# A change to a kernel

A Trainium2 kernel in Tile. Each change is traced through the code before it is run; then its result is given, and at the end why.

## The inputs

From the reference program:

~~~python
D_MODEL = 2048
BATCH = 1
SEQ = 256
DEPTH = 1
HEAD_DIM = 128
A_Q_HEADS = 8
A_KV_HEADS = 2
A_GROUP = A_Q_HEADS // A_KV_HEADS
A_HALF_WINDOW = 128
A_BLOCK = 128
B_PATTERNS = ((128, 1), (512, 4), (2048, 16))
B_N_GROUPS = len(B_PATTERNS)
B_HEADS_PER_GROUP = 4
B_HEADS = B_N_GROUPS * B_HEADS_PER_GROUP
B_BLOCK = 64
N_BUCKETS = 32
MAX_DISTANCE = 1024
N_BIAS_HEADS = A_Q_HEADS + B_HEADS
A_Q_W = A_Q_HEADS * HEAD_DIM
A_KV_W = A_KV_HEADS * HEAD_DIM
B_W = B_HEADS * HEAD_DIM
B_OUT_W = B_HEADS_PER_GROUP * HEAD_DIM
IN_PROJ_W = A_Q_W + 2 * A_KV_W + 3 * B_W + 2 * D_MODEL
D_FF = 11 * D_MODEL // 4
CONV_WIDTH = 3
PLE_DIM = 256
RMS_EPS = 1e-6
NEG_INF = -1e30
kernel_name = "hybrid_gated_window_dilated_encoder"
_drawn_inputs = setup_inputs
def setup_inputs(seed: int = 0) -> dict:
    key = jax.random.key(seed)
    ks = jax.random.split(key, 20)
    f32 = jnp.float32
    def nrm(k, shape, scale):
        return jax.random.normal(k, shape, f32) * scale
    def gain(k, shape):
        return 1.0 + 0.05 * jax.random.normal(k, shape, f32)
    return {
        "x": nrm(ks[0], (BATCH, SEQ, D_MODEL), 1.0),
        "p": nrm(ks[1], (DEPTH, BATCH, SEQ, PLE_DIM), 1.0),
        "rel_bias_table": nrm(ks[2], (N_BUCKETS, N_BIAS_HEADS), 0.5),
        "attn_norm": gain(ks[3], (DEPTH, D_MODEL)),
        "w_in": nrm(ks[4], (DEPTH, D_MODEL, IN_PROJ_W), D_MODEL ** -0.5),
        "sink_a": nrm(ks[5], (DEPTH, A_Q_HEADS), 0.5),
        "w_branch_a": nrm(ks[6], (DEPTH, A_Q_W, D_MODEL), A_Q_W ** -0.5),
        "w_branch_b": nrm(ks[7], (DEPTH, B_OUT_W, D_MODEL), B_OUT_W ** -0.5),
        "w_out": nrm(ks[8], (DEPTH, D_MODEL, D_MODEL), D_MODEL ** -0.5),
        "ffn_norm": gain(ks[9], (DEPTH, D_MODEL)),
        "w_ffn_gate": nrm(ks[10], (DEPTH, D_MODEL, D_FF), D_MODEL ** -0.5),
        "w_ffn_up": nrm(ks[11], (DEPTH, D_MODEL, D_FF), D_MODEL ** -0.5),
        "conv_w": nrm(ks[12], (DEPTH, CONV_WIDTH, D_FF), CONV_WIDTH ** -0.5),
        "conv_b": nrm(ks[13], (DEPTH, D_FF), 0.02),
        "w_ffn_down": nrm(ks[14], (DEPTH, D_FF, D_MODEL), D_FF ** -0.5),
        "ple_norm": gain(ks[15], (DEPTH, D_MODEL)),
        "w_ple_gate": nrm(ks[16], (DEPTH, D_MODEL, D_MODEL), D_MODEL ** -0.5),
        "w_ple_proj": nrm(ks[17], (DEPTH, PLE_DIM, D_MODEL), PLE_DIM ** -0.5),
        "final_norm": gain(ks[18], (D_MODEL,)),
    }
def setup_inputs(seed=0):
    import zlib
    import numpy as np
    out = dict(_drawn_inputs(seed))
    spreads = {}
    factors = {'attn_norm': 6.223, 'sink_a': 8.0, 'conv_b': 25.226, 'ple_norm': 54.928, 'ffn_norm': 6.725}
    for name, (base, spread) in spreads.items():
        noise = np.random.default_rng([zlib.crc32(name.encode()), seed]).standard_normal(out[name].shape)
        drawn = base * np.exp(spread * noise) if base else spread * noise
        out[name] = __import__('jax').numpy.asarray(drawn.astype(out[name].dtype))
    for name, factor in factors.items():
        out[name] = (out[name] * factor).astype(out[name].dtype)
    return out
~~~

## The kernel

This version passes the check below. Parts that the changes do not touch are left out, as marked.

~~~python
import math
from contextlib import ExitStack
import numpy as np
import concourse.bass as bass
import concourse.tile as tile
from concourse import mybir
from concourse._compat import with_exitstack
F32 = mybir.dt.float32
FR = mybir.dt.float32r
AF = mybir.ActivationFunctionType
ALU = mybir.AluOpType
AX = mybir.AxisListType
P = 128
T = 256
D = 2048
KC = D // P
HD = 128
QH, KVH = 8, 2
GRP = QH // KVH
HALF_A = 128
PATTERNS = ((128, 1), (512, 4), (2048, 16))
NG, HG = 3, 4
BH = NG * HG
NH = QH + BH
NBUCK = 32
MAXD = 1024
FF = 11 * D // 4
FC = FF // P
FHALF = FC // 2
EPS = 1e-6
NEG = -1e30
SCALE = HD ** -0.5
PIECE = 16
SUB = 8
AW = 3 * P
BW = T + 1
HALVES = [slice(t * P, (t + 1) * P) for t in range(2)]
TWINS = [slice(t, T, 2) for t in range(2)]
GELU_C = math.sqrt(2.0 / math.pi)
QA, KA, VA = 0, 8, 10
QB, KB, VB = 12, 24, 36
GA, GB = 48, 64
def _bucket(rel):
    half = NBUCK // 2
    exact = half // 2
    n = np.abs(rel)
    side = np.where(rel > 0, half, 0)
    nf = np.maximum(n, 1).astype(np.float64)
    large = exact + (np.log(nf / exact) / math.log(MAXD / exact) * (half - exact)).astype(np.int64)
    return side + np.where(n < exact, n, np.minimum(large, half - 1))
def _plan():
    def project(kind, i, n):
        jobs.append((kind, i, n))
    jobs = []
    for g in range(KVH):
        project("k", g, KA + g)
    for h in range(FIRST - KVH):
        project("q", h, QA + h)
    jobs.append(("v", (0, 1), (VA, VA + 1)))
    for h in range(FIRST - KVH, QH):
        project("q", h, QA + h)
    for j in range(HG):
        if j == 0:
            jobs.append(("v", tuple(KVH + i for i in range(HG)), tuple(VB + i for i in range(HG))))
        for g in range(NG):
            project("k", KVH + g * HG + j, KB + g * HG + j)
        if j % 2 == 0:
            far = [g * HG + j + i for i in range(2) for g in range(1, NG)]
            jobs.append(("v", tuple(KVH + i for i in far), tuple(VB + i for i in far)))
        for g in range(NG):
            project("q", QH + g * HG + j, QB + g * HG + j)
    return jobs
FIRST = 7
START = FIRST + 1
WARM = 11
JOINT = 4
LAG = 2
JOINED = 2
WIDE = 2 * T
_JOBS = _plan()
NA = len(_JOBS)
ALT = "SsSsSsSs"
DOWN = "SsSsSsSsSss"
FIRST_GATES = "ssssSsSs"
def _ffn(half):
    jobs = []
    for f in range(FHALF + LAG):
        if f < FHALF:
            jobs.append(("g", half * FHALF + f))
        if f >= LAG:
            jobs.append(("u", half * FHALF + f - LAG))
    return jobs
def _pieces():
    pieces, stages = [], {}
    def blocks(stage, items):
        stages[stage] = range(len(pieces), len(pieces) + len(items) // PIECE)
        for i in range(0, len(items), PIECE):
            pieces.append(("f", items[i:i + PIECE]))
    def quads(stage, n0, n1, pattern, k0=0):
        stages[stage] = range(len(pieces), len(pieces) + len(pattern))
        for i, c in enumerate(pattern):
            a, b = k0 + 2 * i, k0 + 2 * i + 1
            pieces.append((c, [(n0, a), (n1, a), (n1, b), (n0, b)]))
    def wide(stage, n, chunks):
        stages[stage] = range(len(pieces), len(pieces) + chunks // 4)
        for k in range(0, chunks, 4):
            pieces.append(("w", [(n, k + i) for i in range(4)]))
    a = [("w_in", k, j[2]) for k in range(KC) for j in _JOBS[:FIRST]]
    for _, _, n in _JOBS[FIRST:]:
        a += [("w_in", k, c) for k in range(KC) for c in (n if isinstance(n, tuple) else (n,))]
    blocks("A", a)
    for j in range(4):
        quads("B%d" % j, ("w_in", GA * P + j * WIDE), ("w_in", GB * P + j * WIDE), ALT if j else FIRST_GATES)
        wide("ba%d" % j, ("w_branch_a", j * WIDE), QH)
        wide("bb%d" % j, ("w_branch_b", j * WIDE), HG)
    for s in range(2):
        quads("D%d" % s, ("w_out", 2 * s * WIDE), ("w_out", (2 * s + 1) * WIDE), ALT)
    for half in range(2):
        names = {"g": "w_ffn_gate", "u": "w_ffn_up"}
        jobs = [(names[kind], f) for kind, f in _ffn(half)]
        joint = 0 if half else JOINT
        e = [(name, k, f) for k in range(KC) for name, f in jobs[:joint]]
        e += [(name, k, f) for name, f in jobs[joint:] for k in range(KC)]
        blocks("E%d" % half, e)
        for s in range(2):
            quads("F%d%d" % (half, s), ("w_ffn_down", 2 * s * WIDE), ("w_ffn_down", (2 * s + 1) * WIDE),
                  DOWN, half * FHALF)
    for s in range(2):
        stages["pp%d" % s] = [len(pieces)]
        n0, n1 = ("w_ple_proj", 2 * s * WIDE), ("w_ple_proj", (2 * s + 1) * WIDE)
        pieces.append(("s", [(n0, 0), (n1, 0), (n1, 1), (n0, 1)]))
    quads("G0", ("w_ple_gate", 0), ("w_ple_gate", WIDE), ALT)
    for s in (2, 3):
        wide("G%d" % s, ("w_ple_gate", s * WIDE), KC)
    return pieces, stages
_PIECES, _STAGES = _pieces()
_NPIECES = len(_PIECES)
def _unit_list():
    units, of = [], []
    for p, (kind, _) in enumerate(_PIECES):
        if p == 0:
            cuts = [("n", a * P, b * P) for a, b in ((0, 3), (3, 7), (7, 11), (11, PIECE))]
        elif kind == "S":
            cuts = [("n", 0, WIDE), ("n", 2 * WIDE, 4 * WIDE), ("T13", 0, 2 * WIDE), ("T24", 2 * WIDE, 4 * WIDE)]
        else:
            cuts = [("n", 0, 2 * WIDE), ("n", 2 * WIDE, 4 * WIDE)]
        of.append(list(range(len(units), len(units) + len(cuts))))
        units += [(p, *cut) for cut in cuts]
    return units, of
_UNITS, _UNITS_OF = _unit_list()
_FBLOCKS = [(u, o) for p, (kind, _) in enumerate(_PIECES) if kind == "f" for u in _UNITS_OF[p]
            for o in range((_UNITS[u][3] - _UNITS[u][2]) // P)]
_LAST_OF = {u: o for u, o in _FBLOCKS}
_EARLY = [0] + list(np.cumsum([_LAST_OF[u] + 1 for u in range(40)]))
RINGS = {"u": 6, "v": 2}
@with_exitstack
def _encoder(ctx: ExitStack, tc, xt, pt, xrow, cols, gainrow, table, onehot, mask, ident_in, wts, out):
    nc = tc.nc
    const = ctx.enter_context(tc.tile_pool(name="const", bufs=1))
    wpool = ctx.enter_context(tc.tile_pool(name="wpool", bufs=1))
    big = ctx.enter_context(tc.tile_pool(name="big", bufs=1))
    dram = ctx.enter_context(tc.tile_pool(name="dram", bufs=1, space=bass.MemoryType.DRAM))
    ps = ctx.enter_context(tc.tile_pool(name="ps", bufs=1, space=bass.MemoryType.PSUM))
    sc = ctx.enter_context(tc.tile_pool(name="sc", bufs=2))
    BANK = {"M2": 0, "M3": 1, "M4": 2, "M1": 3, "M7": 4, "M5": 5, "M6": 6, "P22": 7}
    RING = {"acc": (0, 1, 2), "sp": (3, 4), "pt": (5, 6), "misc": (7,), "e": (0, 1, 2, 3, 5, 6, 4)}
    turns = {"acc": 1}
    def bank(which, *shape):
        if which in RING:
            n = turns.get(which, 0)
            turns[which] = n + 1
            which = RING[which][n % len(RING[which])]
        else:
            which = BANK[which]
        return ps.tile(list(shape) or [P, 2 * T], F32, name="bank", tag="b%d" % which, bufs=1)
    flat = big.tile([P, KC + KC * T], F32, name="x", tag="R1")
    x = flat[:, KC:].rearrange("p (k t) -> p k t", t=T)
    cl = const.tile([P, 3 * KC + 4 * FC + QH], F32, name="cl")
    nc.scalar.dma_start(flat[:, :KC + T], xt[:, :KC + T])
    ident = const.tile([P, P], F32, name="ident")
    ones = const.tile([P, P], F32, name="ones")
    nc.vector.memset(ones, 1.0)
    mhalf = const.tile([P, 4], F32, name="mhalf")
    nc.vector.memset(mhalf, -0.5)
    warm = const.tile([P, 4], F32, name="warm")
    nc.scalar.activation(warm, mhalf, AF.Tanh)
    idle = bank("misc", P, P)
    for _ in range(WARM):
        nc.tensor.matmul(idle, ones, ones, start=True, stop=True)
    def gain(i, n):
        n += (i - 1) * KC
        return cl[:, n:n + 1] if i else flat[:, KC + n:KC + n + 1]
    def tap(i, f):
        return cl[:, 3 * KC + i * FC + f:3 * KC + i * FC + f + 1]
    sinks = cl[:, 3 * KC + 4 * FC:]
    raws, made = {}, {}
    state = {"raw": 0, "unit": 0, "at": 0, "early": True,
             "u": RINGS["u"], "v": RINGS["v"]}
    def load(r, a=0, b=PIECE):
        if a == 0:
            raws[r] = wpool.tile([P, PIECE * P], F32, name="raw", bufs=3)
        nc.sync.dma_start(raws[r][:, a * P:b * P], wts[r][:, a * P:b * P])
        state["raw"] = r + 1
    def produce():
        u = state["unit"]
        p, kind, a, b = _UNITS[u]
        while state["raw"] < min(p + 3, _NPIECES):
            load(state["raw"])
        raw = raws[p]
        ring = "u" if kind == "n" else "v"
        if kind == "T13":
            q = [raw[:, i * WIDE:(i + 1) * WIDE] for i in range(4)]
            nc.vector.tensor_tensor(raw[:, :2 * WIDE], raw[:, WIDE:3 * WIDE], raw[:, :2 * WIDE], op=ALU.subtract)
            nc.vector.tensor_tensor(q[2], q[2], q[0], op=ALU.subtract)
            nc.vector.tensor_tensor(q[3], q[3], q[2], op=ALU.subtract)
        src = raw[:, a:b]
        pool = wpool if ring == "u" else held["tok"]
        hi = pool.tile([P, b - a], FR, name=ring + "h", bufs=RINGS[ring])
        lo = pool.tile([P, b - a], FR, name=ring + "l", bufs=RINGS[ring])
        nc.scalar.activation(hi, src, AF.Copy)
        nc.vector.tensor_tensor(lo, src, hi.bitcast(F32), op=ALU.subtract)
        made[u] = (hi, lo)
        state["unit"] = u + 1
        state[ring] -= 1
    def pump():
        while not state["early"] and state["unit"] < len(_UNITS):
            p, kind = _UNITS[state["unit"]][:2]
            if state["u" if kind == "n" else "v"] <= 0 or kind != "n" and "tok" not in held:
                break
            produce()
    def weights(u):
        while state["unit"] <= u:
            produce()
        return made[u]
    def drop(u):
        del made[u]
        state["u" if _UNITS[u][1] == "n" else "v"] += 1
        pump()
    def block(acc, m, first, last):
        u, o = _FBLOCKS[state["at"]]
        hi, lo = weights(u)
        w = slice(o * P, (o + 1) * P)
        nc.tensor.matmul(acc, hi[:, w], m, start=first, stop=False, skip_group_check=True)
        nc.tensor.matmul(acc[:, T:], lo[:, w], m[:, :T], start=False, stop=last, skip_group_check=True)
        state["at"] += 1
        if o == _LAST_OF[u]:
            drop(u)
    def unit_blocks(i, todo):
        ends, ks = [], []
        for _ in range(JOINED):
            u = _FBLOCKS[state["at"] + len(ends)][0]
            for o in range(_LAST_OF[u] + 1):
                acc, k, m, first, last = next(todo)
                if not ks:
                    run_due(i, k)
                ks.append(k)
                nc.tensor.matmul(acc, weights(u)[0][:, o * P:(o + 1) * P], m,
                                 start=first, stop=False, skip_group_check=True)
                ends.append((acc, m, last, u, o))
        early = [k for k in ks if k % KC <= 10]
        for k in early:
            run_due(i, k)
        for acc, m, last, u, o in ends:
            nc.tensor.matmul(acc[:, T:], weights(u)[1][:, o * P:(o + 1) * P], m[:, :T],
                             start=False, stop=last, skip_group_check=True)
            if o == _LAST_OF[u]:
                drop(u)
        state["at"] += len(ends)
        for k in ks:
            run_due(i, k)
    def products(i, moving, n, accs):
        def todo():
            for k in range(n):
                for acc in accs:
                    yield acc, k, moving(k), k == 0, k == n - 1
        blocks, end = todo(), state["at"] + n * len(accs)
        while state["at"] < end:
            unit_blocks(i, blocks)
        assert next(blocks, None) is None
    def product(i, moving, n, ring):
        acc = bank(ring)
        products(i, moving, n, [acc])
        return acc
    def value_product(i, paired, n):
        accs = [bank("acc") for _ in range(2)]
        per = SUB // n
        for k0 in range(0, KC, per):
            u, o = _FBLOCKS[state["at"]]
            assert o == 0 and _LAST_OF[u] == SUB - 1
            for t, acc in enumerate(accs):
                tokens = (TWINS if paired else HALVES)[t]
                for k in range(k0, k0 + per):
                    if t == 0:
                        run_due(i, k)
                    hi, lo = (w[:, (k - k0) * n * P:(k - k0 + 1) * n * P] for w in weights(u))
                    xh, xl = (hs[:, k, c:c + T][:, tokens] for c in (0, T))
                    nc.tensor.matmul(acc[:, :n * P], xh, hi, start=(k == 0), stop=False)
                    nc.tensor.matmul(acc[:, :n * P], xh, lo, start=False, stop=False)
                    nc.tensor.matmul(acc[:, :n * P], xl, hi, start=False, stop=(k == KC - 1))
            state["at"] += SUB
            drop(u)
        return accs
    def thirds(acc, stationary, w, first, last):
        (sh, sl), (wh, wl) = stationary, w
        nc.tensor.matmul(acc, sh, wh, start=first, stop=False)
        nc.tensor.matmul(acc, sh, wl, start=False, stop=False)
        nc.tensor.matmul(acc, sl, wh, start=False, stop=last)
    def part(m, t):
        return [m[:, c + t * P:c + (t + 1) * P] for c in (0, T)]
    def quad_stage(stage, moving, combos=None, tags=("M2", "M3", "M4", "P22")):
# ... lines 311 to 313 left out
        def acc(name):
            if name not in accs:
                accs[name] = bank(name)
                return accs[name], True
            return accs[name], False
        for p in pieces:
            kind = _PIECES[p][0]
            for name in (list(tags) * 2 if kind == "s" else ["M1", "M7", "M5", "M6", "M2", "M3", "M4"]):
                left[name] = left.get(name, 0) + 1
        def put(name, stationary, w):
            a, first = acc(name)
            left[name] -= 1
            thirds(a, stationary, w, first, left[name] == 0)
        def cut(u, i):
            return [w[:, i * WIDE:(i + 1) * WIDE] for w in weights(u)]
        for i, p in enumerate(pieces):
            kind = _PIECES[p][0]
            us = _UNITS_OF[p]
            a, b = moving(2 * i), moving(2 * i + 1)
            if kind == "s":
                for g in range(8):
                    run_due(stage, i, g)
                    t, n, c = g // 4, g // 2 % 2, g % 2
                    w = cut(us[c], n if c == 0 else 1 - n)
                    put(tags[2 * t + n], part((a, b)[c], t), w)
                drop(us[0])
                drop(us[1])
            else:
                s = combos(i)
                sums = [(s[:, 0, e], s[:, 1, e]) for e in range(4)]
                for g, (name, stationary, u, c, gone) in enumerate((
                        ("M1", part(a, 0), 0, 0, 0), ("M7", sums[2], 2, 1, None), ("M5", sums[0], 2, 0, 2),
                        ("M6", sums[1], 3, 0, None), ("M2", part(b, 0), 1, 1, None), ("M3", sums[3], 1, 0, 1),
                        ("M4", part(b, 1), 3, 1, 3))):
                    run_due(stage, i, g)
                    put(name, stationary, cut(us[u], c))
                    if gone is not None:
                        drop(us[gone])
        return accs
    def wide_stage(stage, moving, names, joint=1):
        pieces = list(_STAGES[stage])
        accs = [bank(name) for name in names]
        alone = len(pieces) - joint
        for i, span in [(i, 1) for i in range(alone)] + [(alone, joint)]:
            g = 0
            for t in range(2):
                for c in range(4 * span):
                    run_due(stage, i, g)
                    g += 1
                    u = _UNITS_OF[pieces[i + c // 4]][c % 4 // 2]
                    w = [h[:, c % 2 * WIDE:(c % 2 + 1) * WIDE] for h in weights(u)]
                    k = 4 * i + c
                    thirds(accs[t], part(moving(k), t), w, k == 0, k == 4 * len(pieces) - 1)
                    if t and c % 2:
                        drop(u)
        return accs
    keep = tc.keep_in_program_order
    def gather(acc, scale=1.0, u=None, keep=lambda ins: ins):
        t = sc.tile([P, T], F32, name="t")
        keep(nc.scalar.activation(t, acc[:, T:], AF.Copy, scale=scale))
        if u is None:
            u = sc.tile([P, T], F32, name="u")
        if scale == 1.0:
            nc.vector.tensor_tensor(u, acc[:, :T], t, op=ALU.add)
        else:
            nc.vector.scalar_tensor_tensor(u, acc[:, :T], scale, t, op0=ALU.mult, op1=ALU.add)
        return u
    def halves(dst, src):
        nc.scalar.activation(dst[:, :T], src, AF.Copy)
        nc.vector.tensor_tensor(dst[:, T:], src, dst[:, :T].bitcast(F32), op=ALU.subtract)
    def gained(dst, src, g):
        nc.scalar.activation(dst[:, :T], src, AF.Copy, scale=g)
        nc.vector.scalar_tensor_tensor(dst[:, T:], src, g, dst[:, :T].bitcast(F32),
                                       op0=ALU.mult, op1=ALU.subtract)
    def sums(total, columns):
        s = bank("misc", P, len(columns))
        for c, tokens in enumerate(columns):
            keep(nc.tensor.matmul(s[:, c:c + 1], total[:, tokens], ones[:, :1], start=True, stop=True))
        return s
    def root(s, n):
        v = sc.tile([P, n], F32, name="rv")
        nc.vector.tensor_scalar(v, s, 1.0 / D, EPS, op0=ALU.mult, op1=ALU.add)
        r = sc.tile([P, n], F32, name="rr", bufs=4)
        nc.gpsimd.tensor_tensor(r, v, mhalf[:, :n], op=ALU.pow)
        return r
    def diagonal(r):
        dg = sc.tile([P, T], F32, name="rdg", bufs=1)
        for t in range(2):
            nc.vector.tensor_scalar(dg[:, t * P:(t + 1) * P], ident, r[:, t:t + 1], None, op0=ALU.mult)
        return dg
    def spread(key, dg):
        b = bank("misc", P, T)
        nc.tensor.matmul(b, ones, dg, start=True, stop=True)
        rt[key] = sc.tile([P, T], F32, name="rms", bufs=1)
        nc.scalar.activation(rt[key], b, AF.Copy)
    def rms(i, total, key, columns=HALVES):
        def ask():
            rc[key] = root(sums(total, columns), len(columns))
            dg = diagonal(rc[key])
            at(i[1], spread, key, dg)
        at(i[0], ask)
    due, rt, rc, held = {}, {}, {}, {}
    def at(i, f, *a):
        due.setdefault(i, []).append((f, a))
    def run_due(*i):
        for f, a in due.pop(i, []):
            f(*a)
        if i[0] == "B0" and i[1] < 4:
            for k in range(2):
                run_due(NA + i[1], 2 * i[2] + k)
    att = ExitStack()
    ap_ = att.enter_context(tc.tile_pool(name="att", bufs=2))
    ya = big.tile([P, QH, 2 * T], FR, name="ya")
    yb = {}
    hs = big.tile([P, KC, 2 * T], FR, name="hs", tag="R0")
    tot = ap_.tile([P, T], F32, name="tot", bufs=1)
    oh = ap_.tile([NBUCK, 2 * T], F32, name="oh", tag="near", bufs=1)
    mk = ap_.tile([NH, 2 * T], F32, name="mk", tag="s1", bufs=2)
    tb = ap_.tile([NBUCK, NH], F32, name="tb", tag="k", bufs=7)
    order = [(0, 1), (0, 0, 3), (0, 3, 7), (1, 2), (0, 7, 11), (0, 11, PIECE), (2, 3)]
    chunk = 3
    for r in range(1, FIRST):
        need = -(-((r + 1) * PIECE) // FIRST)
        mid = (chunk + need + 1) // 2
        order += [(chunk, mid), (r, 0, SUB), (mid, need), (r, SUB, PIECE)]
        chunk = need
    for step in order:
        if len(step) == 3:
            load(*step)
        elif step[0]:
            cs = slice(KC + step[0] * T, KC + step[1] * T)
            nc.sync.dma_start(flat[:, cs], xt[:, cs])
    nc.sync.dma_start(cl, cols)
    nc.sync.dma_start(ident, ident_in)
    nc.sync.dma_start(oh, onehot)
    nc.sync.dma_start(tb, table)
    nc.sync.dma_start(mk, mask)
    squares = ap_.tile([P, 4, T], F32, name="squares", tag="s3", bufs=1)
    def square(c):
        q = ap_.tile([P, 4, T], F32, name="sq4", tag="v%d" % (2 + c % 2 * 2), bufs=1) if c else squares
        nc.scalar.activation(q, x[:, 4 * c:4 * c + 4, :], AF.Square)
        if c:
            nc.vector.tensor_tensor(squares, squares, q, op=ALU.add)
    firsts = [bank(tag) for tag in ("acc", "acc", "acc", "sp", "sp", "pt", "pt")]
    turns["acc"] = 1
    ready = done = 0
    for step in order:
        if len(step) == 3:
            produce()
        else:
            for k in range(*step):
                gained(hs[:, k, :], x[:, k, :], gain(0, k))
            ready = step[1]
        while state["at"] < min(FIRST * ready, _EARLY[state["unit"]]):
            k, e = divmod(state["at"], FIRST)
            block(firsts[e], hs[:, k, :], k == 0, k == KC - 1)
        while 4 * done + 9 < state["at"] // FIRST:
            square(done)
            done += 1
    def first_gather(i):
        firsts[i] = gather(firsts[i], SCALE if _JOBS[i][0] == "q" else 1.0,
                           ap_.tile([P, T], F32, name="first", tag="k", bufs=7), keep)
    for i in range(2):
        first_gather(i)
    for c in range(done, 4):
        square(c)
    nc.vector.tensor_tensor(squares[:, :2, :], squares[:, :2, :], squares[:, 2:, :], op=ALU.add)
    nc.vector.tensor_tensor(tot, squares[:, 0, :], squares[:, 1, :], op=ALU.add)
    state["early"] = False
    pump()
    b = bank("misc", NH, 2 * T)
    nc.tensor.matmul(b, tb, oh, start=True, stop=True)
    rows = ap_.tile([NH, 2 * T], F32, name="rows", tag="s1", bufs=2)
    keep(nc.vector.tensor_tensor(rows, b, mk, op=ALU.add))
    hold = dram.tile([NH, 2 * T], F32, name="hold")
    nc.sync.dma_start(hold, rows)
    hb = big.tile([P, QH * AW + BH * BW], F32, name="hb", tag="R1")
    hba = hb[:, :QH * AW].rearrange("p (h c) -> p h c", c=AW)
    hbb = hb[:, QH * AW:].rearrange("p (h c) -> p h c", c=BW)
    def bias(h0, n):
        if h0 < QH:
            dst, lines = hba[:, h0:h0 + n, :], [[1, P]]
        else:
            dst, lines = hbb[:, h0 - QH:h0 - QH + n, :], [[2, P]]
        nc.sync.dma_start(dst, bass.AP(tensor=hold.tensor, offset=hold.offset + h0 * 2 * T,
                                       ap=lines + [[2 * T, n], [1, dst.shape[-1]]]))
    def view(a, offset, *dims):
        return bass.AP(tensor=a.tensor, offset=a.offset + offset, ap=[a.ap[0], *([step, n] for step, n in dims)])
    def paired(a, back=False):
        return view(a, T - 1, (-1, P), (-P, 2)) if back else view(a, 0, (1, P), (P, 2))
    def pairs(a):
        return view(a, 0, (2, P), (1, 2))
    qs, ks, vs = {}, {}, {}
    def thrice(out, stationary, moving, first=True, last=True):
        (sh, sl), (mh, ml) = stationary, moving
        nc.tensor.matmul(out, sh, ml, start=first, stop=False, skip_group_check=True)
        nc.tensor.matmul(out, sl, mh, start=False, stop=False, skip_group_check=True)
        nc.tensor.matmul(out, sh, mh, start=False, stop=last, skip_group_check=True)
    def scores(heads, y):
        n = len(heads)
        wide = T if n == 1 else 2 * T
        s = ap_.tile([P, 2, wide], F32, name="s", tag="s%d" % n, bufs=2 if n == 1 else 1)
        h, k = heads[0]
        sp = bank("sp", P, 2, T)
        for t in range(2):
            thrice(sp[:, t, :], [qs[h][:, c + t * P:c + (t + 1) * P] for c in (0, T)], [ks[k][:, :T], ks[k][:, T:]])
        a, step = (hba[:, h, :], P) if n == 1 else (hbb[:, h - QH, :], 1)
        nc.vector.tensor_tensor(s[:, :, :T], sp, view(a, 0, (step, 2), (1, T)), op=ALU.add)
        if n > 1:
            sp = bank("sp", P, 2, T)
            for g, (h, k) in enumerate(heads[1:]):
                for t in range(2):
                    nc.tensor.matmul(sp[:, t, g * P:(g + 1) * P], qs[h][:, t * P:(t + 1) * P],
                                     ks[k][:, (1 - t) * P:(2 - t) * P], start=True, stop=True)
            for g, (h, k) in enumerate(heads[1:]):
                nc.vector.tensor_tensor(s[:, :, T + g * P:T + (g + 1) * P], sp[:, :, g * P:(g + 1) * P],
                                        view(hbb[:, h - QH, :], 1, (0, 2), (2, P)), op=ALU.add)
        mx = ap_.tile([P, 2], F32, name="mx")
        nc.vector.tensor_reduce(mx, s, axis=AX.X, op=ALU.max)
        nm = ap_.tile([P, 2], F32, name="nm")
        if n == 1:
            sk = sinks[:, y:y + 1]
            nc.vector.tensor_scalar(nm, mx, sk, -1.0, op0=ALU.max, op1=ALU.mult)
        else:
            nc.vector.tensor_scalar(nm, mx, -1.0, None, op0=ALU.mult)
        den = ap_.tile([P, 2], F32, name="den")
        for t in range(2):
            nc.scalar.activation(s[:, t, :], s[:, t, :], AF.Exp, bias=nm[:, t:t + 1], accum_out=den[:, t:t + 1])
        if n == 1:
            es = ap_.tile([P, 2], F32, name="es")
            nc.scalar.activation(es, nm, AF.Exp, bias=sk)
            nc.vector.tensor_tensor(den, den, es, op=ALU.add)
        rd = ap_.tile([P, 32], F32, name="rd")
        nc.vector.reciprocal(rd[:, :2], den)
        for t in range(2):
            nc.vector.tensor_scalar(s[:, t, :], s[:, t, :], rd[:, t:t + 1], None, op0=ALU.mult)
        return s
    def turn(s):
        n = s.shape[-1] // P
        near = ap_.tile([P, 2, 2, T], FR, name="near", bufs=1)
        far = ap_.tile([P, 2, T], F32, name="far", bufs=1) if n > 2 else None
        for c in range(0, n, 2):
            p = bank("pt", P, 2, T)
            for k in range(2):
                for t in range(2):
                    nc.tensor.transpose(p[:, k, t * P:(t + 1) * P], s[:, t, (c + k) * P:(c + k + 1) * P], ident)
            if c:
                nc.scalar.activation(far, p, AF.Copy)
            else:
                nc.scalar.activation(near[:, 0], p, AF.Copy)
                nc.vector.tensor_tensor(near[:, 1], p, near[:, 0].bitcast(F32), op=ALU.subtract)
        return near, far
    def values(w, heads, y):
        near, far = w
        o = bank(held.get("out", "misc"), P, T)
        for t in range(2):
            thrice(o, vs[heads[0][1]][t], [near[:, c, t, :] for c in range(2)], t == 0, t == 1 and len(heads) == 1)
        for g, (_, k) in enumerate(heads[1:]):
            for t in range(2):
                nc.tensor.matmul(o[:, t * P:(t + 1) * P], vs[k][1 - t], far[:, g, t * P:(t + 1) * P],
                                 start=False, stop=(g == len(heads) - 2), skip_group_check=True)
        if y >= QH:
            yb[y - QH] = big.tile([P, 2 * T], FR, name="yb", tag="yb%d" % (y - QH))
        row = ya[:, y] if y < QH else yb[y - QH]
        hi, lo = row[:, :T], row[:, T:]
        if len(heads) == 1:
            ov = o[:, ::-1]
        else:
            ov, hi, lo = paired(o, True), pairs(hi), pairs(lo)
        nc.scalar.activation(hi, ov, AF.Copy)
        nc.vector.tensor_tensor(lo, ov, hi.bitcast(F32), op=ALU.subtract)
    def attend(i, heads, y):
        def first():
            s = scores(heads, y)
            def second():
                w = turn(s)
                at((i + 3, 4), values, w, heads, y)
            at((i + 2, 11 if len(heads) == 1 else 12), second)
        at((i + 1, 9), first)
    def after(job, i, acc, u=None):
        kind, n = job[0], job[1]
        if kind == "v":
# ... lines 596 to 599 left out
            if near:
                v = ap_.tile([P, 2, 2, w], FR, name="v", tag="v%d" % len(n), bufs=1)
            else:
                j = (n[0] - KVH) % HG
                v = [big.tile([P, 2, T], F32, name="vf", tag="yb%d" % (j + i)) for i in range(2)]
# ... lines 605 to 621 left out
        if near:
            r = ap_.tile([P, 2 * T], FR, name=kind + "f", bufs=4 if kind == "q" else 2)
# ... lines 624 to 635 left out
        else:
            r = ap_.tile([P, T], F32, name=kind, bufs=4 if kind == "q" else 7)
# ... lines 638 to 648 left out
        kind, n = job[:2]
# ... lines 650 to 670 left out
    def open_tok():
        att.close()
        held["tok"] = ctx.enter_context(tc.tile_pool(name="tok", bufs=1))
    def outputs():
        held["c"] = [held["tok"].tile([P, 2 * WIDE], F32, name="c", tag="c%d" % (t + 1)) for t in range(2)]
        return held["c"]
    def row_sums(stage, last, finish):
        names = ("M2", "M3", "M4", "P22")
        def first():
            c = outputs()
            a = held["accs"]
            nc.scalar.activation(c[0][:, cut[0]], a["M1"], AF.Copy)
            nc.vector.tensor_tensor(c[0][:, cut[1]], a["M6"], c[0][:, cut[0]], op=ALU.add)
            nc.vector.tensor_tensor(c[1][:, cut[0]], a["M7"], c[0][:, cut[1]], op=ALU.add)
            nc.vector.tensor_tensor(c[0][:, cut[1]], a["M5"], c[0][:, cut[1]], op=ALU.add)
            nc.vector.tensor_tensor(c[1][:, cut[1]], a["M5"], c[1][:, cut[0]], op=ALU.add)
        def end(t, n):
            finish(t, n, held["accs"][names[2 * t + n]])
# ... lines 689 to 692 left out
    def quads(stage, moving, combos, finish):
        last = len(_STAGES[stage]) - 1
        row_sums(stage, last, finish)
        quad_stage(stage, moving, combos)
        run_due(stage, last, 8)
    def sums_of(u, tag):
        tok = held["tok"]
        f = tok.tile([P, 4, P], F32, name="cmb")
        x11, x21, x12, x22 = (u[:, k, t * P:(t + 1) * P] for k in range(2) for t in range(2))
        nc.vector.tensor_tensor(f[:, 0], x21, x22, op=ALU.add)
        nc.vector.tensor_tensor(f[:, 2], x11, x21, op=ALU.subtract)
        nc.vector.tensor_tensor(f[:, 1], f[:, 0], x11, op=ALU.subtract)
        nc.vector.tensor_tensor(f[:, 3], x12, f[:, 1], op=ALU.subtract)
        s = tok.tile([P, 2, 4, P], FR, name="S", tag="S%d" % tag)
        nc.scalar.activation(s[:, 0], f, AF.Copy)
        nc.vector.tensor_tensor(s[:, 1], f, s[:, 0].bitcast(F32), op=ALU.subtract)
        return s
    combos = {}
    def combine(key, m, pair, tag):
        u = held["tok"].tile([P, 2, T], F32, name="pair", bufs=2)
        both = m[:, 2 * pair:2 * pair + 2].bitcast(F32)
        nc.vector.tensor_tensor(u, both[:, :, :T], both[:, :, T:], op=ALU.add)
        combos[key, pair] = sums_of(u, tag)
    def turn_back(which, pair, dst, src, scale):
        p = bank(which, P, 2, T)
        for k in range(2):
# ... lines 719 to 728 left out
    def merged_pair(which, pair, c):
        turn_back(which, pair, held["merged"], lambda t: c[t][:, pair % 2 * T:(pair % 2 + 1) * T], None)
    def merged_turns(stage, j, c):
        for i, when in enumerate(((stage, 0, 3), (stage, 1, 1))):
            at(when, merged_pair, "P22", 2 * j + i, c)
    def halved(r):
        h = sc.tile([P, 2], F32, name="rh", bufs=1)
        nc.vector.tensor_scalar(h, r[:, :2], 0.5, None, op0=ALU.mult)
        return h
# ... lines 738 to 741 left out
    for j in range(4):
        def gated(t, n, a):
            c = held["c"][t][:, cut[n]]
            nc.vector.tensor_tensor(c, a, c, op=ALU.add)
            a = c
            nc.scalar.activation(c, a, AF.Tanh, scale=rh[:, t:t + 1])
# ... lines 748 to 753 left out
        if j == 0:
            held["merged"] = big.tile([P, KC, 2 * T], FR, name="merged", tag="R1")
        c = held["c"]
        for half, (stage, y, names) in enumerate((("ba%d" % j, lambda k: ya[:, k, :], ("M1", "M6")), ("bb%d" % j, yb.get, ("M7", "M5")))):
# ... lines 758 to 764 left out
    xr = big.tile([P, 2, D], F32, name="xr", tag="ya")
    def load_rows(n):
        keep(nc.sync.dma_start(xr[:, :, cut[n]], xrow[:, :, cut[n]]))
    def residual(stage, s, moving, key, square):
        wide = slice(2 * s * WIDE, 2 * (s + 1) * WIDE)
        def finish(t, n, a):
            r = xr[:, t, cut[2 * s + n]]
            nc.vector.tensor_tensor(r, r, a, op=ALU.add)
            if n:
                nc.vector.tensor_tensor(xr[:, t, wide], xr[:, t, wide], held["c"][t], op=ALU.add)
            if n and square:
                nc.scalar.activation(held["c"][t], xr[:, t, wide], AF.Square,
                                     accum_out=held["ssq"][:, s, t:t + 1])
        quads(stage, moving, lambda i: combos[key, i], finish)
    def rows_pair(which, pair, dst, scale):
        turn_back(which, pair, dst, lambda t: xr[:, t, pair * T:(pair + 1) * T], scale)
    def rows_root():
        q = sc.tile([P, 2], F32, name="rs", bufs=1)
        nc.vector.tensor_tensor(q, held["ssq"][:, 0], held["ssq"][:, 1], op=ALU.add)
        return root(q, 2)
# ... lines 785 to 787 left out
    held["ssq"] = sc.tile([P, 2, 2], F32, name="ssq", bufs=1)
    residual("D0", 0, lambda k: held["merged"][:, k, :], "merged", True)
    hf = big.tile([P, KC, 2 * T], FR, name="hf", tag="R0")
# ... lines 791 to 795 left out
    def norm_columns():
        at(("E0", 11), spread, 1, diagonal(rows_root()))
    at(("E0", 8), norm_columns)
    def activation_row(k):
        k %= FHALF
        return held["act"][1][k - 16] if 16 <= k < 20 else held["act"][k // 20 * 2][:, k - k // 20 * 20, :]
    def both(a):
        return view(a, 0, (0, 2), (1, T))
    def mlp(kind, n, acc):
        tok, k = held["tok"], n % 2
        if kind == "g":
            if k == 0:
                held["gate"] = tok.tile([P, 2, 2, T], F32, name="gw", tag="c%d" % (n // 2 % 2 + 1))
# ... lines 809 to 825 left out
        else:
            if k == 0:
                held["pair"] = tok.tile([P, 2, T], F32, name="pair", bufs=2)
# ... lines 829 to 847 left out
    def load_last():
        held["pr"] = held["tok"].tile([P, 2, T], F32, name="pair", bufs=2)
        keep(nc.sync.dma_start(held["pr"], pt))
    def split_last():
        for k in range(2):
            ph_.append(sc.tile([P, T], FR, name="t"))
            pl_.append(sc.tile([P, T], FR, name="u"))
            nc.scalar.activation(ph_[k], held["pr"][:, k], AF.Copy)
            nc.vector.tensor_tensor(pl_[k], held["pr"][:, k], ph_[k].bitcast(F32), op=ALU.subtract)
    for half in range(2):
        held["act"] = [big.tile([P, 16, 2 * T], FR, name="act", tag="R1"),
                       [big.tile([P, 2 * T], FR, name="act1", tag="yb%d" % i) for i in range(4)],
                       held["tok"].tile([P, 2, 2 * T], FR, name="act2")]
# ... lines 861 to 866 left out
        for (kind, n), a in zip(jobs, accs):
            mlp(kind, n, a)
        turns["e"] = 0
        for kind, n in jobs[joint:]:
            mlp(kind, n, product(stage, lambda k: hf[:, k, :], KC, "e"))
        if half:
            at(("F10", 2, 0), load_last)
            at(("F10", 9, 0), split_last)
            held["ssq"] = sc.tile([P, 2, 2], F32, name="ssq", bufs=1)
        residual("F%d0" % half, 0, activation_row, "act", half)
        if half:
            pl = big.tile([P, KC, 2 * T], FR, name="pl", tag="R0")
# ... lines 879 to 883 left out
    last = big.tile([P, 6 * 2 * WIDE], F32, name="last", tag="R1")
# ... lines 885 to 889 left out
    def ple_root():
        held["rp"] = halved(rows_root())
# ... lines 892 to 896 left out
        def __init__(self, k):
            self.k = k
        def __getitem__(self, i):
            c = i[1]
            h = (ph_, pl_)[c.start >= T][self.k]
            return h[:, c.start % T:c.start % T + P]
    for s in range(2):
        def project(t, n, a):
            nc.scalar.activation(ph[:, t, cut[2 * s + n]], a, AF.Copy, scale=0.5)
# ... lines 906 to 909 left out
    ssq = sc.tile([P, 2, 5], F32, name="ssq3", bufs=1)
    def ple(t, n, a, c):
        r = xr[:, t, cut[n]]
        nc.scalar.activation(c, a, AF.Tanh, scale=held["rp"][:, t:t + 1])
        nc.vector.scalar_tensor_tensor(c, c, 1.0, ph[:, t, cut[n]], op0=ALU.add, op1=ALU.mult)
        nc.vector.tensor_tensor(r, r, c, op=ALU.add)
        nc.scalar.activation(c, r, AF.Square, accum_out=ssq[:, t, n:n + 1])
        nc.vector.tensor_tensor(r, r, gains[:, cut[n]], op=ALU.mult)
    def first_rows(t, n, a):
        c = held["c"][t][:, cut[n]]
        nc.vector.tensor_tensor(c, a, c, op=ALU.add)
        ple(t, n, c, c)
# ... lines 922 to 926 left out
    known = sc.tile([P, 2], F32, name="known", bufs=1)
    nc.vector.tensor_reduce(known, ssq[:, :, :3], axis=AX.X, op=ALU.add)
    nc.vector.tensor_scalar(known, known, D * EPS, None, op0=ALU.add)
    for t in range(2):
# ... lines 931 to 937 left out
        v = sc.tile([P, 1], F32, name="v3")
        keep(nc.vector.tensor_tensor(known[:, t:t + 1], known[:, t:t + 1], ssq[:, t, 3:4], op=ALU.add))
        keep(nc.vector.tensor_scalar(v, ssq[:, t, 4:], known[:, t:t + 1], 1.0 / D, op0=ALU.add, op1=ALU.mult))
        r = sc.tile([P, 1], F32, name="r3")
# ... lines 942 to 955 left out
    wts = np.empty((_NPIECES, P, PIECE * P), f)
    for i, (kind, items) in enumerate(_PIECES):
# ... lines 958 to 961 left out
        wts[i] = np.concatenate(cols, axis=1)
    feats = lambda a: np.asarray(a).reshape(-1, P).T
    xt = np.asarray(inputs["x"])[0].T.reshape(KC, P, T).transpose(1, 0, 2)
    xt = np.concatenate([feats(inputs["attn_norm"][0]), xt.reshape(P, KC * T)], axis=1)
# ... lines 966 to 968 left out
    cols = np.concatenate(
        [feats(inputs["ffn_norm"][0]), feats(inputs["ple_norm"][0]),
         feats(inputs["final_norm"]), feats(cw[0]), feats(cw[1]), feats(cw[2]), feats(inputs["conv_b"][0]),
         np.broadcast_to(np.asarray(inputs["sink_a"])[0], (P, QH))], axis=1)
    gainrow = np.broadcast_to(np.asarray(inputs["final_norm"]), (P, D))
    rel = np.arange(2 * T) - (T - 1)
    onehot = (np.arange(NBUCK)[:, None] == _bucket(rel)[None, :]).astype(f)
    mask = np.zeros((NH, 2 * T), f)
# ... lines 977 to 985 left out
def kernel(**inputs):
# ... lines 987 to 990 left out
    for name, a in _layout(inputs).items():
        a = np.ascontiguousarray(a)
        arrays[f"in_{name}"] = a
        args.append(nc.dram_tensor(f"in_{name}", a.shape, mybir.dt.from_np(a.dtype), kind="ExternalInput").ap())
    args.append(nc.dram_tensor("out_0", (P, 2, D), F32, kind="ExternalOutput").ap())
# ... lines 996 to 1001 left out
~~~

## The check

Each version is built for the chip and then run in the instruction-level simulator with its race detector on. The run must end, and the outputs must be finite and agree with the reference within bounds. A version can fail by a data race, a semaphore race, a deadlock, NaN or inf, wrong values, a read of memory that it has not written, or a refusal by the build. The simulator fills memory that was never written with NaN and refuses most reads of bytes that still belong to an earlier tile. Tile gives a tile its slot at its first write; tiles of one tag take their slots in the order in which the code first writes them, while other ready work may be reordered; a deadlock over slots is found when the kernel is built.

## Change 1, to the kernel above

~~~diff
--- before.py
+++ after.py
@@ -134,14 +134,16 @@
         wide("G%d" % s, ("w_ple_gate", s * WIDE), KC)
     return pieces, stages
 _PIECES, _STAGES = _pieces()
+_SUMS_AT = {}
 _NPIECES = len(_PIECES)
 def _unit_list():
     units, of = [], []
     for p, (kind, _) in enumerate(_PIECES):
         if p == 0:
             cuts = [("n", a * P, b * P) for a, b in ((0, 3), (3, 7), (7, 11), (11, PIECE))]
-        elif kind == "S":
-            cuts = [("n", 0, WIDE), ("n", 2 * WIDE, 4 * WIDE), ("T13", 0, 2 * WIDE), ("T24", 2 * WIDE, 4 * WIDE)]
+        elif kind in "SZ":
+            cuts = [("n", 0, WIDE), (kind + "13", 0, 2 * WIDE), (kind + "24", 2 * WIDE, 4 * WIDE),
+                    ("n", 2 * WIDE, 4 * WIDE)]
         else:
             cuts = [("n", 0, 2 * WIDE), ("n", 2 * WIDE, 4 * WIDE)]
         of.append(list(range(len(units), len(units) + len(cuts))))
@@ -152,7 +154,18 @@
             for o in range((_UNITS[u][3] - _UNITS[u][2]) // P)]
 _LAST_OF = {u: o for u, o in _FBLOCKS}
 _EARLY = [0] + list(np.cumsum([_LAST_OF[u] + 1 for u in range(40)]))
-RINGS = {"u": 6, "v": 2}
+SPLIT, ROUND = 12, 7
+AHEAD = 4
+def _loads():
+    loads, of = [], {}
+    for p, us in enumerate(_UNITS_OF):
+        for u in us:
+            if _UNITS[u][1][0] != "S":
+                of[u] = len(loads)
+                loads.append((u, p, None))
+        loads += [(None, q, half) for q in _SUMS_AT.get(p, ()) for half in range(2)]
+    return loads, of
+_LOADS, _LOAD_OF = _loads()
 @with_exitstack
 def _encoder(ctx: ExitStack, tc, xt, pt, xrow, cols, gainrow, table, onehot, mask, ident_in, wts, out):
     nc = tc.nc
@@ -193,40 +206,74 @@
     def tap(i, f):
         return cl[:, 3 * KC + i * FC + f:3 * KC + i * FC + f + 1]
     sinks = cl[:, 3 * KC + 4 * FC:]
-    raws, made = {}, {}
-    state = {"raw": 0, "unit": 0, "at": 0, "early": True,
-             "u": RINGS["u"], "v": RINGS["v"]}
-    def load(r, a=0, b=PIECE):
-        if a == 0:
-            raws[r] = wpool.tile([P, PIECE * P], F32, name="raw", bufs=3)
-        nc.sync.dma_start(raws[r][:, a * P:b * P], wts[r][:, a * P:b * P])
-        state["raw"] = r + 1
+    raws, made, sums_in = {}, {}, {}
+    state = {"load": 0, "unit": 0, "at": 0, "early": True, "free": ROUND}
+    def load():
+        u, p, half = _LOADS[state["load"]]
+        state["load"] += 1
+        t = wpool.tile([P, 2 * WIDE], F32, name="w", bufs=SPLIT)
+        if u is None:
+            a, b, src = 2 * half * WIDE, 2 * (half + 1) * WIDE, wts[p]
+            raws[p, half] = t
+        else:
+            raws[u] = t
+            kind, a, b = _UNITS[u][1:]
+            if kind[0] == "Z":
+                src = sums_in[p]
+            else:
+                src = wts[p]
+                if _PIECES[p][0] == "S" and a == 0:
+                    b = 2 * WIDE
+        nc.sync.dma_start(t[:, :b - a], src[:, a:b])
+    def sums_of_weights(p):
+        us = _UNITS_OF[p]
+        a, b = (raws[us[i]] for i in (0, 3))
+        t, v = (wpool.tile([P, 2 * WIDE], F32, name="w", bufs=SPLIT) for _ in range(2))
+        raws[us[1]], raws[us[2]] = t, v
+        q = [w[:, i * WIDE:(i + 1) * WIDE] for w in (a, b) for i in range(2)]
+        s1, s3, s2, s4 = (w[:, i * WIDE:(i + 1) * WIDE] for w in (t, v) for i in range(2))
+        nc.vector.tensor_tensor(s1, q[1], q[0], op=ALU.subtract)
+        nc.vector.tensor_tensor(s2, q[2], s1, op=ALU.subtract)
+        nc.vector.tensor_tensor(s3, q[2], q[1], op=ALU.subtract)
+        nc.vector.tensor_tensor(s4, q[3], s2, op=ALU.subtract)
+    def keep_sums(p):
+        a, b = (raws[p, i] for i in range(2))
+        q = [w[:, i * WIDE:(i + 1) * WIDE] for w in (a, b) for i in range(2)]
+        nc.vector.tensor_tensor(q[1], q[1], q[0], op=ALU.subtract)
+        nc.vector.tensor_tensor(q[2], q[2], q[1], op=ALU.subtract)
+        nc.vector.tensor_tensor(q[3], q[3], q[2], op=ALU.subtract)
+        nc.vector.tensor_tensor(q[0], q[2], q[0], op=ALU.subtract)
+    def store_sums(p):
+        sums_in[p] = dram.tile([P, 4 * WIDE], F32, name="sums%d" % p)
+        for half in range(2):
+            cs = slice(2 * half * WIDE, 2 * (half + 1) * WIDE)
+            nc.sync.dma_start(sums_in[p][:, cs], raws.pop((p, half)))
     def produce():
         u = state["unit"]
         p, kind, a, b = _UNITS[u]
-        while state["raw"] < min(p + 3, _NPIECES):
-            load(state["raw"])
-        raw = raws[p]
-        ring = "u" if kind == "n" else "v"
-        if kind == "T13":
-            q = [raw[:, i * WIDE:(i + 1) * WIDE] for i in range(4)]
-            nc.vector.tensor_tensor(raw[:, :2 * WIDE], raw[:, WIDE:3 * WIDE], raw[:, :2 * WIDE], op=ALU.subtract)
-            nc.vector.tensor_tensor(q[2], q[2], q[0], op=ALU.subtract)
-            nc.vector.tensor_tensor(q[3], q[3], q[2], op=ALU.subtract)
-        src = raw[:, a:b]
-        pool = wpool if ring == "u" else held["tok"]
-        hi = pool.tile([P, b - a], FR, name=ring + "h", bufs=RINGS[ring])
-        lo = pool.tile([P, b - a], FR, name=ring + "l", bufs=RINGS[ring])
-        nc.scalar.activation(hi, src, AF.Copy)
-        nc.vector.tensor_tensor(lo, src, hi.bitcast(F32), op=ALU.subtract)
+        us = _UNITS_OF[p]
+        last = us[-1] if _PIECES[p][0] == "S" else u
+        while state["load"] < min(_LOAD_OF[last] + 1 + AHEAD, len(_LOADS)):
+            load()
+        if u == us[0]:
+            for q in _SUMS_AT.get(p - 1, ()):
+                keep_sums(q)
+            if _PIECES[p][0] == "S":
+                sums_of_weights(p)
+        if u == us[1]:
+            for q in _SUMS_AT.get(p - 1, ()):
+                store_sums(q)
+        n = b - a
+        w = raws.pop(u)[:, :n]
+        hi = wpool.tile([P, 2 * WIDE], FR, name="h", bufs=ROUND)[:, :n]
+        lo = wpool.tile([P, 2 * WIDE], FR, name="l", tag="w", bufs=SPLIT)[:, :n]
+        nc.scalar.activation(hi, w, AF.Copy)
+        nc.vector.tensor_tensor(lo, w, hi.bitcast(F32), op=ALU.subtract)
         made[u] = (hi, lo)
         state["unit"] = u + 1
-        state[ring] -= 1
+        state["free"] -= 1
     def pump():
-        while not state["early"] and state["unit"] < len(_UNITS):
-            p, kind = _UNITS[state["unit"]][:2]
-            if state["u" if kind == "n" else "v"] <= 0 or kind != "n" and "tok" not in held:
-                break
+        while not state["early"] and state["unit"] < len(_UNITS) and state["free"] > 0:
             produce()
     def weights(u):
         while state["unit"] <= u:
@@ -234,7 +281,7 @@
         return made[u]
     def drop(u):
         del made[u]
-        state["u" if _UNITS[u][1] == "n" else "v"] += 1
+        state["free"] += 1
         pump()
     def block(acc, m, first, last):
         u, o = _FBLOCKS[state["at"]]
@@ -341,10 +388,11 @@
             else:
                 s = combos(i)
                 sums = [(s[:, 0, e], s[:, 1, e]) for e in range(4)]
+                z = int(kind == "Z")
                 for g, (name, stationary, u, c, gone) in enumerate((
-                        ("M1", part(a, 0), 0, 0, 0), ("M7", sums[2], 2, 1, None), ("M5", sums[0], 2, 0, 2),
-                        ("M6", sums[1], 3, 0, None), ("M2", part(b, 0), 1, 1, None), ("M3", sums[3], 1, 0, 1),
-                        ("M4", part(b, 1), 3, 1, 3))):
+                        ("M1", part(a, 0), 0, 0, 0), ("M7", sums[2], 1, 1 - z, None), ("M5", sums[0], 1, z, 1),
+                        ("M6", sums[1], 2, 0, None), ("M4", part(b, 1), 2, 1, 2),
+                        ("M2", part(b, 0), 3, 1, None), ("M3", sums[3], 3, 0, 3))):
                     run_due(stage, i, g)
                     put(name, stationary, cut(us[u], c))
                     if gone is not None:
@@ -426,7 +474,7 @@
     ya = big.tile([P, QH, 2 * T], FR, name="ya")
     yb = {}
     hs = big.tile([P, KC, 2 * T], FR, name="hs", tag="R0")
-    tot = ap_.tile([P, T], F32, name="tot", bufs=1)
+    tot = ap_.tile([P, T], F32, name="tot", tag="far", bufs=1)
     oh = ap_.tile([NBUCK, 2 * T], F32, name="oh", tag="near", bufs=1)
     mk = ap_.tile([NH, 2 * T], F32, name="mk", tag="s1", bufs=2)
     tb = ap_.tile([NBUCK, NH], F32, name="tb", tag="k", bufs=7)
@@ -439,7 +487,7 @@
         chunk = need
     for step in order:
         if len(step) == 3:
-            load(*step)
+            load()
         elif step[0]:
             cs = slice(KC + step[0] * T, KC + step[1] * T)
             nc.sync.dma_start(flat[:, cs], xt[:, cs])
~~~

### Trace

1. The diff, hunk by hunk.
 - `_SUMS_AT = {}` is new. In `_unit_list`, an "S" piece now has units n[0:512], S13, S24, n[1024:2048], in that order.
 - `RINGS` gives way to `SPLIT, ROUND = 12, 7`, `AHEAD = 4` and the list `_LOADS`/`_LOAD_OF`.
 - `load`, `produce`, `pump` and `drop` are rewritten. Tag "raw" (3 slots of 8 KiB) and tags uh, ul, vh, vl go. Tag "w" has 12 slots of 4 KiB, shared by loaded weights, the S sums and every `lo`; tag "h" has 7 slots of 4 KiB for `hi`.
 - `keep_sums` and `store_sums` are added.
 - `quad_stage` takes units in a new order: M4 before M2 and M3, with new unit indices and drops.
 - `tot` moves to tag "far".
 - The start loop calls `load()` without arguments.

2. `_LOADS`. With `_SUMS_AT` empty, no (None, q, half) entries arise, so `keep_sums` and `store_sums` never run. No piece has kind "Z" (patterns are ALT, DOWN, FIRST_GATES, of "S" and "s"), so `z` is 0. Entries are one per unit, except S13 and S24. For piece 0 these are units 0 to 3, and for pieces 1 to 6 two units each. `_LOAD_OF[u]` equals u through the f pieces.

3. Do the widths match the old start loads? Piece 0 has cuts 0:3, 3:7, 7:11, 11:16 times 128, the same as the four steps of `order`. The steps (r, 0, SUB), (r, SUB, PIECE) are 8*128 = 1024 = 2*WIDE columns, the same as the two units. The widest tile is 1024 floats, or 4096 bytes. Contents agree.

4. The S arithmetic. Old: q0' = q1-q0 and q1' = q2-q1 in one instruction; q2' = q2-q0'; q3' = q3-q2'. New: `s1` = q1-q0, `s2` = q2-s1, `s3` = q2-q1, `s4` = q3-s2. T13 was (q0', q1') and `t` is (s1, s3); T24 was (q2', q3') and `v` is (s2, s4). Unit 0 has b = WIDE, but `load` widens it with `b = 2 * WIDE`, so q[1] is written before it is read. The values agree.

5. The products. M7 used old unit 2 column 1 and now uses unit 1 column `1 - z` = 1. M5 uses unit 1 column 0. M6 and M4 use unit 2 (S24), columns 0 and 1. M2 uses unit 3 column 1, M3 column 0; unit 3 is n[1024:2048], formerly unit 1. Every drop follows the last use: 0 after M1, 1 after M5, 2 after M4, 3 after M3. The products are right. Some lines of `quad_stage` and `row_sums` are left out; nothing printed there conflicts with the exchange of M4 with M2 and M3.

6. Space, in bytes, during attention, from printed tiles. big: R1 32768, R0 32768, ya 16384, yb 8192, together 90112. const is about 2016. wpool: 12*4096 + 7*4096 = 77824 (before: 3*8192 + 12*4096 = 73728). sc is about 6656. att: near 4096, far 2048, s1 4096, s3 4096, k 7168, v2 4096, v4 8192, qf 8192, kf 4096, q 4096, small ones about 512, together 50688. The sum is about 227296, against 224 KiB = 229376. The passing version, about 224224 with `tot` apart, already exceeds 208 KiB, so the 16 KiB scratch is evidently not deducted in this build. Of the full 224 KiB, before any smaller reserve, about 2080 bytes remain. Hidden lines could add tiles, but the growth is only 4096 - 1024 = 3072 bytes, and no printed line overflows. In the tok phase the v rings (16 KiB) are gone.

7. `tot` in "far": `tot` is [P, T] and `far` [P, 2, T], with one slot. `tot` is written at the start and read by row sums for the first norm; the first `far` comes from `turn` of a group with three heads, much later. No printed dependency leads from those sums to a later `far`, so this part holds on what is shown.

8. The steady state of tag "w". In an f, s or w piece, `produce` holds its own raw tile and 4 ahead (5), at most 6 older `lo`, and writes one `lo`: 12 of 12. In an S piece: 2 raw, 4 ahead, `t` and `v` make 8, plus up to 6 older `lo` and a new one, 15 in all. Is that a cycle? The older `lo` are read by matmuls that need no later "w" tile, so those matmuls can be scheduled and free slots. The piece itself needs 8 + 1 = 9 slots, then 7 + 2, 6 + 3 and 5 + 4. It gets through with waiting.

9. The start. The first loop over `order` does only loads:
   `if len(step) == 3: load()`.
   Steps of length 3: (0,0,3), (0,3,7), (0,7,11), (0,11,16) give 4, and r = 1 to 6 give 2 each, 12. The total is 16 calls, each making a new tile with `name="w", bufs=SPLIT` and writing it by `nc.sync.dma_start(t[:, :b - a], ...)`. The first `produce()` is in the second loop, after all 16.
   Tiles 1 to 12 take the twelve slots. Tile 13 (unit 12) needs one of them back.

10. What gives a slot back? Tile 1 (unit 0) is read by `nc.scalar.activation(hi, w, AF.Copy)` and by `nc.vector.tensor_tensor(lo, w, hi.bitcast(F32), ...)`. The second writes `lo`, which is `wpool.tile(..., name="l", tag="w", bufs=SPLIT)`, a tile of the same tag. At `produce` of unit 0 the while loop asks for `state["load"] < min(0 + 1 + 4, ...)`; `state["load"]` is 16, so nothing more loads and `lo` of unit 0 is the 17th tile of "w".

11. Could `lo` of unit 0 pass the waiting loads? Tiles of one tag are first written in the order of the code, so the 17th comes after the 13th to 16th. The 13th waits for the release of one of tiles 1 to 12. Each of those is released only after its subtraction into a `lo` tile, the earliest being the 17th. The 17th waits behind the 13th. Reordering other ready work, such as the `hi` copies, `gained` and the warming matmuls, frees no slot of "w". The cycle is closed on every schedule.

12. Why this did not arise before: seven raw tiles passed through three slots, but `ul` had its own tag with six slots. Raw tile 0 could therefore be read out and released while raw tile 3 waited. The shared tag removes that way out.

13. Remaining: `hi` has 7 slots and `free` starts at 7. During the early phase `produce` runs regardless of `free`, but `block` consumes units in order, and the h tag alone forms no cycle. The DMA writes and DVE/ACT reads of "w" tiles are ordered by Tile; no race is seen.

14. Weighing: the arithmetic, indices and drops are sound, and space is tight but fits by the printed tiles. The certain fault is 16 start loads in a tag of 12 slots, whose release depends on a 17th tile of the same tag. It should be met when the kernel is built, as a deadlock over slots, before any value is computed. The lesser possibility is a space refusal from hidden tiles.

Verdict before the run: it deadlocks (chance of passing: 4 in 100).

### Result

The version deadlocked.

~~~text
DeadlockException: Deadlock detected!
Tile h_284 (needed by I-286, InstActivation from kernel.py::270) is waiting for a slot of tag 'h' (without tag= or offset=, a tile's tag is its name) of pool 'wpool' (bufs=7); all of that tag's slots are held by h_164, h_174, h_188, h_200, h_218, h_240, h_262.
Tile w_138 (needed by I-139, InstDMACopy from kernel.py::227) is waiting for a slot of tag 'w' (without tag= or offset=, a tile's tag is its name) of pool 'wpool' (bufs=12); all of that tag's slots are held by w_103, w_105, w_108, w_110, w_114, w_117, w_120, w_123, w_126, w_129, w_132, w_135.
If the tiles on a line above must be live at the same time, raise bufs= for their tag or give some of them another tag.
  line 1044, in kernel: with tile.TileContext(nc) as tc:
~~~

## Trying a fix

Steps 9 to 11 found it: w_138 is the thirteenth start load, twelve "w" tiles hold every slot, and no `lo` can follow; h_284 is the eighth `hi`, waiting behind them. At most `SPLIT - 1` start loads leave room for the first `lo`.

~~~diff
--- before.py
+++ after.py
@@ -488,5 +488,6 @@
     for step in order:
         if len(step) == 3:
-            load()
+            if state["load"] < SPLIT - 1:
+                load()
         elif step[0]:
             cs = slice(KC + step[0] * T, KC + step[1] * T)
~~~

Eleven start loads leave the twelfth slot for the first `lo`; its subtraction frees a raw tile for the next one. From unit 7 on, `produce` fetches the remaining loads, in the same order, and early matmuls release the `lo` tiles. Space does not grow. Remaining risks are S pieces, which need older `lo` tiles released before `t` and `v`, and left-out callbacks that meet the new product order or tight space. These seem smaller than the chance of success. Chance of passing: 80 in 100.

The patched version passed the check.

The pass confirms that eleven start loads in twelve slots break the cycle, and it clears the S pieces, the new product order and the space that the forecast left open; on a chip the patched version was not run. The patch cures the fault. Five of the sixteen start loads are now issued by `produce`, after the input copies in the code. No other place needs mending.

## Why change 1 failed

By the check's stated rule, tiles of one tag are first written in code order. A loaded tile and the `lo` computed from it may therefore share a tag only if a slot is still open when the first `lo` comes. Before the change, loads waited in tag "raw" and each `lo` had slots of its own in "ul" or "vl", so the output of a subtraction never waited for a slot behind a later load.

On a chip. The build stops while the instructions are being ordered, so no program exists and nothing reaches a chip.

The trace in hindsight. The forecast of a deadlock was right, and steps 9 to 11 decided it. The message's h line is the copies running ahead, which step 11 allowed for.

Step 2 is false where it says that `_LOAD_OF[u]` equals u "through the f pieces": that holds only up to the first S piece. The f pieces of E0 and E1 come after S pieces, whose S13 and S24 units have no load. The verdict does not rest on it.

The counts of step 8 stand: 2 + 4 + 2 + 6 + 1 = 15 in an S piece, with the four ahead counted from `_LOAD_OF[last] + 1`. Its claim "It gets through with waiting" was argued but not run at that point. The patched version keeps that code and passes, which settles this doubt and the space doubt of step 6, whose total rested on printed tiles alone.

To carry over. When a change puts loaded tiles and the tiles computed from them under one tag, count the first writes in code order up to and including the last one that the first release needs, start-up loads included, and compare with `bufs`.
